# A change to a kernel

A Trainium2 kernel in raw Bass. Each change is traced through the code before it is run; then its result is given, and at the end why.

## The inputs

From the reference program:

~~~python
D_MODEL = 1024
BATCH = 1
SEQ = 512
DEPTH = 2
GRID_W = 64
CTX_LEN = 256
N_MIXERS = 2
CHUNK_A = 128
D_A = 2 * D_MODEL
GROUPS_A = 8
RET_HEADS = 4
RET_DK = D_MODEL // RET_HEADS
RET_DV = 2 * RET_DK
RET_CHUNK = 128
QK_W = RET_HEADS * RET_DK
V_W = RET_HEADS * RET_DV
B_IN_W = 2 * QK_W + 3 * V_W
ROPE_BASE = 10000.0
D_FF = 4 * D_MODEL
LN_EPS = 1e-5
DN_ALPHA = (2 * DEPTH) ** 0.25
DN_BETA = (8 * DEPTH) ** -0.25
N_A_LAYERS = (DEPTH + 1) // 2
N_B_LAYERS = DEPTH // 2
kernel_name = 'hybrid_gmlp_retention_deepnorm_dit'
_drawn_inputs = setup_inputs
def setup_inputs(seed: int = 0) -> dict:
    key = jax.random.key(seed)
    ks = jax.random.split(key, 26)
    f32 = jnp.float32
    def nrm(k, shape, scale=1.0):
        return jax.random.normal(k, shape, f32) * scale
    h_idx = jnp.arange(RET_HEADS, dtype=f32)
    decay_base = -(5.0 + h_idx) * jnp.log(2.0)
    return {
        'x': nrm(ks[0], (BATCH, SEQ, D_MODEL)),
        'c': nrm(ks[1], (BATCH, D_MODEL)),
        'ctx': nrm(ks[2], (BATCH, CTX_LEN, D_MODEL)),
        'c_ctx': nrm(ks[3], (D_MODEL,)),
        'ada_w': nrm(ks[4], (DEPTH, D_MODEL, 6 * D_MODEL), D_MODEL ** -0.5),
        'ada_b': nrm(ks[5], (DEPTH, 6 * D_MODEL), 0.02),
        'ln1_g': 1.0 + nrm(ks[6], (DEPTH, D_MODEL), 0.02),
        'ln1_b': nrm(ks[7], (DEPTH, D_MODEL), 0.02),
        'ln2_g': 1.0 + nrm(ks[8], (DEPTH, D_MODEL), 0.02),
        'ln2_b': nrm(ks[9], (DEPTH, D_MODEL), 0.02),
        'ffn_w1': nrm(ks[10], (DEPTH, D_MODEL, D_FF), D_MODEL ** -0.5),
        'ffn_w2': nrm(ks[11], (DEPTH, D_FF, D_MODEL), D_FF ** -0.5 * DN_BETA),
        'a_w_in': nrm(ks[12], (N_A_LAYERS, D_MODEL, 2 * D_A), D_MODEL ** -0.5),
        'a_b_in': nrm(ks[13], (N_A_LAYERS, 2 * D_A), 0.02),
        'a_ln_g': 1.0 + nrm(ks[14], (N_A_LAYERS, D_A), 0.02),
        'a_ln_b': nrm(ks[15], (N_A_LAYERS, D_A), 0.02),
        'a_w_s': nrm(ks[16], (N_A_LAYERS, GROUPS_A, CHUNK_A, CHUNK_A), CHUNK_A ** -0.5),
        'a_b_s': 1.0 + nrm(ks[17], (N_A_LAYERS, GROUPS_A, CHUNK_A), 0.02),
        'a_w_out': nrm(ks[18], (N_A_LAYERS, D_A, D_MODEL), D_A ** -0.5 * DN_BETA),
        'b_w_in': nrm(ks[19], (N_B_LAYERS, D_MODEL, B_IN_W), D_MODEL ** -0.5),
        'b_decay': jnp.broadcast_to(decay_base, (N_B_LAYERS, 2, RET_HEADS)) + nrm(ks[20], (N_B_LAYERS, 2, RET_HEADS), 0.05),
        'b_w_out': nrm(ks[21], (N_B_LAYERS, V_W, D_MODEL), V_W ** -0.5 * DN_BETA),
    }
def setup_inputs(seed=0):
    import zlib
    import numpy as np
    out = dict(_drawn_inputs(seed))
    spreads = {}
    factors = {'a_b_in': 8.0, 'a_ln_g': 8.0, 'a_ln_b': 8.0, 'a_b_s': 8.0}
    for name, (base, spread) in spreads.items():
        noise = np.random.default_rng([zlib.crc32(name.encode()), seed]).standard_normal(out[name].shape)
        drawn = base * np.exp(spread * noise) if base else spread * noise
        out[name] = jnp.asarray(drawn.astype(out[name].dtype))
    for name, factor in factors.items():
        out[name] = (out[name] * factor).astype(out[name].dtype)
    return out
~~~

## The kernel

This version passes the check below. Parts that the changes do not touch are left out, as marked.

~~~python
import math
from contextlib import ExitStack
import concourse.bass as bass
from concourse import mybir
F32 = mybir.dt.float32
F32R = mybir.dt.float32r
ACT = mybir.ActivationFunctionType
ALU = mybir.AluOpType
P = 128
D = 1024
KC = D // P
LAT, CTX = 4, 2
TILES0 = LAT + CTX
# ... lines 14 to 19 left out
HEADS, DK, DV = 4, 256, 512
CH = 4
PIECES_A = 2048 // 512
PIECES_F = 4096 // 512
UNIT = 1024
RAW, SPL = 4, 2
# ... lines 26 to 41 left out
def _blocks(order, unit, half1, swept, phase=None):
    out = []
    early = [(f"ln0.{kc}", ln_at(phase, 0, kc)[0], "AD"[kc % 2]) for kc in range(LN_EARLY[phase])] if phase else []
    if phase in ("ln0a", "ln0b"):
# ... lines 46 to 59 left out
def _mod(group, units, rows=None):
# ... lines 61 to 111 left out
GATES = [(1, 0, True), (6, 2, True), (5, 4, True), (3, 6, True), (7, 6, True), (2, 0, False), (4, 6, False)]
# ... lines 113 to 115 left out
    for q, b, _ in products:
# ... lines 117 to 128 left out
     dict(units=8, stage=2 * CH, full=2 * CH, add=2 * TILES0)),
    ("gmlpz", 1, _GMLP + _blocks(LN_ORDER["ln0a"], 4, HALF1["gmlpz"], TILES0 - 1, "ln0a"),
     dict(units=8, stage=2 * CH, full=2 * CH, add=2 * TILES0)),
# ... lines 132 to 135 left out
     dict(units=8, splits=CH + len(PRODUCTS0), stage=2 * CH, full=6, add=2 * TILES0)),
# ... lines 137 to 139 left out
     dict(units=20, splits=12 + 2 * len(GATES), stage=18, full=16, add=2 * LAT)),
# ... lines 141 to 145 left out
     dict(units=8, stage=CH, full=CH)),
# ... lines 147 to 159 left out
BASE = {}
_sum = dict.fromkeys(PER["v"], 0)
for _n in ORDER:
    BASE[_n] = dict(_sum)
# ... lines 164 to 166 left out
def count(kind, phase, i, j):
    return i * PER[phase][kind] + (BASE[phase][kind] + j + 1)
def before(kind, phase, i=0):
    return i * PER[phase][kind] + BASE[phase][kind]
def step_of(phase, i, label):
    return count("step", phase, i, [s[0] for s in STEPS[phase]].index(label))
# ... lines 173 to 175 left out
def drained(phase, i, label):
    steps = STEPS[phase]
    at = [s[0] for s in steps].index(label)
    who = steps[at][2]
    mine = [s[0] for s in steps if s[2] == who]
    for order in OTHER_ORDER.get(phase, ()):
        if label in order:
            first = min(mine.index(x) for x in order)
# ... lines 184 to 189 left out
def occupants(phase, i, label):
    steps = STEPS[phase]
    at = [s[0] for s in steps].index(label)
# ... lines 193 to 197 left out
    if not (isinstance(i, int) and i == 0) and not implied(phase, label):
        same = [s for s in steps if s[1] == bank][-1]
        who, value = drained(phase, i, same[0])
# ... lines 201 to 209 left out
def build(nc, w_units, mod0_units, mod1_units, xT_d, x_d, ctx_d, cols_d, cvec_d, wsT_d, bs_d, bv_d, ln_d, decay_d, dist_d, rope_d,
          small_d, out_d):
    keep = ExitStack()
    with keep:
        def sem(name):
            return keep.enter_context(nc.semaphore(name))
        def sb(name, shape, dt=F32, scope=keep):
            return scope.enter_context(nc.sbuf_tensor(name, shape, dt))
        hT_hi = sb("hT_hi", [P, KC, TOK0], F32R)
        hT_lo = sb("hT_lo", [P, KC, TOK0], F32R)
        raw = sb("raw", [P, RAW, UNIT])
# ... lines 221 to 224 left out
        stage = sb("stage", [P, 2, 512])
# ... lines 226 to 286 left out
        lnbc0 = sb("lnbc0", [P, 2, D], scope=at_norm)
# ... lines 288 to 315 left out
        gx21, gx22, gx11 = (sb(f"gx{x}", [P, UNIT], scope=at_gates) for x in ("21", "22", "11"))
# ... lines 317 to 336 left out
        w_in = [sem(f"w_in{s}") for s in range(RAW)]
# ... lines 338 to 347 left out
        t_base0 = [sem(f"t_base0_{x}") for x in range(4)]
        t_sum0 = [sem(f"t_sum0_{x}") for x in range(4)]
# ... lines 350 to 357 left out
        shifted0 = sem("shifted0")
# ... lines 359 to 369 left out
        mode_in = [[sem(f"mode_in{x}_{g}") for g in range(len(MOD_LOADS[x]))] for x in range(EIGHTHS)]
# ... lines 371 to 378 left out
        lo_done = sem("lo_done")
# ... lines 380 to 384 left out
        stage_lo = sem("stage_lo")
# ... lines 386 to 400 left out
        res_mul = sem("res_mul")
        res_base = sem("res_base")
        res_added = sem("res_added")
        lnbc_scaled = sem("lnbc_scaled")
# ... lines 405 to 419 left out
        mod_used = sem("mod_used")
        mod0_used = sem("mod0_used")
# ... lines 422 to 427 stand in the diff
        def res(t):
            return res_lat[:, t, :] if t < LAT else res_ctx[:, t - LAT, :]
        def gate_of(t):
            return gate_lat if t < LAT else gate_ctx
        def unit_in(phase, i, k):
            if phase in ("heads", "headz"):
                return head_unit_in(i + (HEADS - 1 if phase == "headz" else 0), k)
# ... lines 435 to 466 stand in the diff
              "headz": {OUT + 1 + n: xw1[n] for n in range(3)},
              "ffn1z": {0: [x[:, :] for x in in_scr], 1: (w_hi[:, 0, :], w_lo[:, 0, :]), 2: (w_hi[:, 1, :], w_lo[:, 1, :]),
                        3: [x[:, :] for x in in_v1], 4: [x[:, :] for x in in_scr], 5: xw1[0], 6: xw1[1], 7: xw1[2]},
              "ffn0a": {1: [x[:, :] for x in in_mod1], 2: [x[:, :] for x in in_s4]},
              "heads": {1: [x[:, :] for x in in_s4], 2: [x[:, :] for x in in_mod1]},
# ... lines 472 to 475 left out
        def halves_of(phase, k, i=0):
# ... lines 477 to 489 left out
        B11, B12, B22, B21 = range(4)
        T3, T1, T2, T4 = range(4)
        S3, S1, S2, S4 = range(4)
        BLOCK_RAW = {CH: B11, CH + 2: B21, CH + 6: B22}
        BLOCK_SUM = {CH + 1: T3, CH + 3: T4, CH + 4: T1, CH + 5: T2}
        UNIT_OF = (0, 2, 3, 1)
# ... lines 496 to 501 left out
        first, second = slice(0, KC // 2), slice(KC // 2, KC)
        t_first, t_second = slice(0, HALF0), slice(HALF0, TOK0)
        OPERANDS0 = {1: (hT_hi[:, first, t_first], hT_lo[:, first, t_first]), 6: (s2_hi, s2_lo), 5: (s1_hi, s1_lo), 3: (s4_hi, s4_lo),
                     7: (hT_hi[:, first, t_second], hT_lo[:, first, t_second]), 2: (hT_hi[:, second, t_first], hT_lo[:, second, t_first]),
                     4: (hT_hi[:, second, t_second], hT_lo[:, second, t_second])}
# ... lines 507 to 513 stand in the diff
        GATE_OPERANDS = {1: (hT_hi[:, first, g_first], hT_lo[:, first, g_first]),
                         6: (kcs(s_y[:, 0, :]), kcs(s_y[:, 1, :])), 5: (kcs(s_gs[:, 0, :]), kcs(s_gs[:, 1, :])),
                         3: (kcs(s_q[:, 0, :]), kcs(s_q[:, 1, :])), 7: (kcs(s_q[:, 0, :]), kcs(s_q[:, 1, :])),
# ... lines 517 to 562 left out
        def ln_stage(phase, m, w):
            if m < 2:
                return stage[:, m, 0:w]
            if phase == "ln1a":
                return ln_st1[:, m - 2, 0:w]
            return ln_st0[:, m - 2, 0:w]
# ... lines 569 to 575 stand in the diff
        BWD_AT = [1536, 2048, 1664, 1024]
        XN_V = PIECES_A * TILES0
        XN_BASE = {"ln0a": XN_V, "ln0b": XN_V + 5, "ln1a": XN_V + 10}
        NB_BASE = {"ln0a": 0, "ln0b": 5, "ln1a": 10}
        XL_BASE = {"ln0a": 0, "ln0b": 1, "ln1a": 2}
# ... lines 581 to 612 left out
        block = keep.enter_context(nc.Block())
        @block.sync
        def _(sp):
            def weights(u, i=0, per=0):
                if u >= RAW:
                    more = BASE["ffn1a"]["splits"] - BASE["ffn1a"]["units"] if u >= BASE["ffn1a"]["units"] else 0
                    sp.wait_ge(lo_done, i * per + (u - RAW + 1 + more))
                sp.dma_start(raw[:, u % RAW, :], w_units[i * per + u]).then_inc(w_in[u % RAW], 16)
            def mods_q(q, n):
                sp.wait_ge(pe_step, mod_done("v0", 0, 2 * (q - 2) + 1, n))
                s = KC * (q % 2) + n
                unit = mod0_units[KC * (q // 2) + n].rearrange("p (b h c) -> p b h c", b=2, h=2)[:, :, q % 2, :]
                sp.dma_start(mod_q[s].rearrange("p (b c) -> p b c", b=2), unit).then_inc(modq_in[s], 16)
# ... lines 626 to 745 left out
            def piece_loads(p):
                at, split = BASE["ffn0"]["units"] + 8 * p, before("splits", *piece0(p))
# ... lines 748 to 768 left out
                sp.wait_ge(t_sum0[T4], 16 * (p + 1))
# ... lines 770 to 806 left out
            def head_loads(h):
                phase, i = head_at(h)
                at, split = BASE["heads"]["units"] + 20 * h, before("splits", phase, i)
# ... lines 810 to 858 stand in the diff
            sp.wait_ge(pe_step, step_of("headz", 0, "ob0"))
            load_lnbc(lnbc1, 4)
            sp.wait_ge(dve_drain, drained("headz", 0, "down1.0")[1])
            load_gate(3, 1)
            def load_base(p, x):
                if p:
                    sp.wait_ge(lo_done, before("splits", "ffn1", p - 1) + T_SPLIT[x] + 1)
                sp.dma_start(wsum[:, x, :], w_units[BASE["ffn1"]["units"] + 8 * p + CH + UNIT_OF[T_BASE[x]]]).then_inc(t_base[x], 16)
            for u in range(at + 2, at + 6):
                weights(u)
            sp.wait_ge(pe_step, step_of("ffn1a", 0, "up3.0"))
# ... lines 870 to 873 left out
            for p in range(PIECES_F - 2):
                at, split = BASE["ffn1"]["units"] + 8 * p, before("splits", "ffn1", p)
# ... lines 876 to 878 left out
                for x in range(4):
                    sp.wait_ge(lo_done, split + x + 1)
                    load(at + 9 if x == B12 else at + CH + UNIT_OF[x], x)
                sp.wait_ge(lo_done, split + CH + 1)
# ... lines 883 to 885 left out
                sp.wait_ge(lo_done, split + CH + 3)
# ... lines 887 to 890 left out
                sp.wait_ge(lo_done, split + CH + NPROD)
                load(at + 10, B22)
            for k in range(CH):
                sp.wait_ge(lo_done, before("splits", "ffn1z") + k + 1)
# ... lines 895 to 908 left out
        def _(pe):
            def free(phase, i, label):
                for who, value in occupants(phase, i, label):
                    pe.wait_ge(DRAIN[who], value)
# ... lines 913 to 950 left out
            def down(phase, i, k0, tiles, a_hi, a_lo, ready, late=None, rows=None, columns=None, rows1=None, columns1=None):
                for half in range(2):
                    for q in range(2):
# ... lines 954 to 968 left out
                        if late and half == 0:
                            first, last_t = late[:-1], late[-1]
# ... lines 971 to 1091 left out
            def ln(phase, g, kcs):
                t0, t1 = LN_GROUPS[phase][g]
                if g == 0:
                    pe.wait_ge(xn_ready, XN_BASE[phase] + (t1 - t0))
                else:
                    pe.wait_ge(xn_ready, XN_BASE[phase] + LN_ACT[phase])
                    pe.wait_ge(xn_last, XL_BASE[phase] + len(LN_ORDER[phase]) - LN_ACT[phase])
                for kc in kcs:
                    free(ln_in(phase, g, kc), 0, f"ln{g}.{kc}")
                    b, at = ln_at(phase, g, kc)
                    for t in range(t0, t1):
                        last = nc.tensor.transpose(bank[b][:, at + (t - t0) * P:at + (t - t0 + 1) * P],
                                                   res(t)[:, kc * P:(kc + 1) * P], ident[:, :])
                    last.then_inc(pe_step, 1)
# ... lines 1106 to 1441 left out
            def ffn1(phase, p, first=False):
# ... lines 1443 to 1446 left out
                def ready(c, t):
                    if t == 0:
                        pe.wait_ge(stage_lo, count("stage", phase, p, c))
# ... lines 1450 to 1453 left out
            def strassen(p):
                for c in range(CH):
                    feature_unit("ffn1", p, c, [(f"up{c}.0", 0, TOKL)])
                for n, (q, b, opens) in enumerate(PRODUCTS):
                    pe.wait_ge(lo_done, before("splits", "ffn1", p) + CH + n + 1)
                    pe.wait_ge(stage_lo, count("stage", "ffn1", p, n))
# ... lines 1460 to 1477 left out
        @block.scalar
        def _(act):
            def split_hi(phase, i, k, used):
                if isinstance(i, int) and count("units", phase, i, k) > TOTAL["units"]:
                    return
# ... lines 1483 to 1490 stand in the diff
                    act.wait_ge(pe_step, used)
                nc.scalar.activation(halves_of(phase, k, i)[0], raw[:, s, :], ACT.Copy).then_inc(hi_done, 1)
            def stage_split(phase, i, j, out, width):
                q = BASE[phase]["stage"] + j
# ... lines 1495 to 1498 left out
            def used_unit(phase, i, k):
                return step_of(phase, i, UNIT_END[phase][k])
            def block_hi(p, n):
# ... lines 1502 to 1507 left out
                else:
                    s, value = unit_in("ffn1", p, CH + BLOCK_RAW[n] if n >= CH else n)
                    act.wait_ge(w_in[s], value)
# ... lines 1511 to 1513 left out
            def block0_hi(p, n):
                phase, i = piece0(p)
                if n in SUM0_OF:
                    act.wait_ge(t_sum0[SUM0_OF[n]], 16 * (p + 1))
                    src = wsum0[:, SLOT0[SUM0_OF[n]], :]
                else:
                    s, value = unit_in(phase, i, UNIT0_OF[n])
                    act.wait_ge(w_in[s], value)
# ... lines 1522 to 1527 left out
            def ffn0(p):
# ... lines 1529 to 1534 left out
                def relu(j):
                    act.wait_ge(pe_step, step_of(phase, i, f"q2.{j}"))
                    act.wait_ge(stage_lo, count("stage", phase, i, 4 + j) - 2)
# ... lines 1538 to 1622 left out
            def ln(phase):
                def normalise(n):
                    t = LN_ORDER[phase][n]
                    act.wait_ge(nbias_ready, NB_BASE[phase] + n + 1)
                    nc.scalar.activation(res(t), res(t), ACT.Identity, bias=nbias[:, n:n + 1], scale=rstd[:, t:t + 1])\
                        .then_inc(xn_ready, 1)
                for n in range(min(LN_ACT[phase], LAT)):
                    normalise(n)
                act.wait_ge(col_ready, COL_READY[phase])
                scale, shift = COLS[phase]
                for g, (t0, t1) in enumerate(LN_GROUPS[phase]):
                    v, w = (0 if t0 < LAT else 1), (t1 - t0) * P
                    for kc in range(0, KC, 2):
                        m = (KC * g + kc) // 2
                        odd = kc + 1
                        if m == 2 and LN_ACT[phase] > LAT:
                            normalise(LAT)
                        act.wait_ge(pe_step, step_of(ln_in(phase, g, odd), 0, f"ln{g}.{odd}"))
                        act.wait_ge(stage_lo, BASE[phase]["stage"])
                        b, at = ln_at(phase, g, kc)
                        nc.scalar.activation(ln_stage(phase, m, w), bank[b][:, at:at + w], ACT.Identity,
                                             bias=shift[:, kc, v:v + 1], scale=scale[:, kc, v:v + 1])\
                            .then_inc(act_drain, 1)
                        b, at = ln_at(phase, g, odd)
                        nc.scalar.activation(hT_hi[:, odd, t0 * P:t1 * P], bank[b][:, at:at + w], ACT.Identity,
                                             bias=shift[:, odd, v:v + 1], scale=scale[:, odd, v:v + 1])\
                            .then_inc(stage_hi, 1)
                        act.wait_ge(act_drain, drained(ln_in(phase, g, kc), 0, f"ln{g}.{kc}")[1])
                        nc.scalar.activation(hT_hi[:, kc, t0 * P:t1 * P], ln_stage(phase, m, w), ACT.Copy)\
                            .then_inc(stage_hi, 1)
                act.wait_ge(stage_lo, BASE[phase]["stage"] + 2 * KC)
# ... lines 1654 to 1790 left out
            def operand1_hi(n):
                _, src, out = SUMS1[n]
                act.wait_ge(s_sum0, 4 + n + 1)
                nc.scalar.activation(out[:, 0, :], src[:, :], ACT.Copy).then_inc(s_hi0, 1)
            def head(phase, i, h, first=False):
# ... lines 1796 to 1820 left out
                        .then_inc(exp_done, 1)
                for t in range(TILES0):
# ... lines 1823 to 1829 stand in the diff
                        .then_inc(act_drain, 1)
                def gate_split(n):
                    split_hi(phase, i, GATE + n, step_of(phase, i, f"s{TILES0 - 1}") if n < 4 else used_unit(phase, i, GATE + n - 4))
# ... lines 1833 to 1883 left out
                split_hi(phase, i, OUT, used_unit(phase, i, OUT - 2))
                gate(2, "g4.0")
                gate(3, "g4.1")
                if phase == "heads":
                    split_hi(phase, i, OUT + 1, used_unit(phase, i, OUT - 1))
                else:
                    for k in range(OUT + 1, OUT + 4):
                        split_hi(phase, i, k, step_of(phase, i, "g2.1"))
                    split_hi("ffn1a", 0, 0, used_unit(phase, i, OUT - 1))
                for t in reversed(range(LAT)):
                    act.wait_ge(pe_step, step_of(phase, i, f"y{t}"))
                    nc.scalar.activation(act_hi1[:, :, t * P:(t + 1) * P],
                                         bank[4 + t][:, :].rearrange("p (a b) -> p a b", a=CH), ACT.Copy)\
                        .then_inc(psum_hi, 1)
                    if phase == "headz" and t == 1:
                        split_hi("ffn1a", 0, 1, step_of(phase, i, "ob0"))
                if phase == "headz":
                    split_hi("ffn1a", 0, 2, None)
                if phase == "heads":
                    for k in range(OUT + 2, OUT + 6):
                        split_hi(phase, i, k, used_unit(phase, i, k - 2))
            head("heads", 0, 0, True)
            with nc.scalar.Fori(1, HEADS - 1) as h:
                head("heads", h, h)
            head("headz", 0, HEADS - 1)
# ... lines 1909 to 1917 left out
            def scale_part(t, c, step):
                act.wait_ge(end_step, step)
                act.wait_ge(rstd_ready, BASE_STAT["ln1b"] + t + 1)
                nc.scalar.activation(res(t)[:, c], res(t)[:, c], ACT.Copy, scale=rstd[:, t:t + 1]).then_inc(scaled, 1)
# ... lines 1922 to 1934 left out
        def _(dve):
# ... lines 1936 to 1940 left out
            def split_lo(phase, i, k):
                if isinstance(i, int) and count("units", phase, i, k) > TOTAL["units"]:
                    return
                dve.wait_ge(hi_done, count("splits", phase, i, k))
                s, _ = unit_in(phase, i, k)
                hi, lo = halves_of(phase, k, i)
                tt(lo, raw[:, s, :], f32(hi), ALU.subtract).then_inc(lo_done, 1)
            def stage_lo_part(phase, i, j, out, hi, width):
# ... lines 1949 to 1953 left out
                tt(out, src, f32(hi), ALU.subtract).then_inc(stage_lo, 1)
            def stage_slot(phase, i, j, width):
# ... lines 1956 to 1958 left out
                dve.wait_ge(stage_lo, count("stage", phase, i, j) - 2)
# ... lines 1960 to 2028 left out
                e = BASE[phase]["add"] + half * tiles + t
                dve.wait_ge(pe_step, step_of(phase, i, f"down{half}.{t}"))
                if not (isinstance(i, int) and e + i * PER[phase]["add"] < 2):
                    dve.wait_ge(res_added, count("add", phase, i, half * tiles + t) - 2)
# ... lines 2033 to 2242 left out
            def gate_sum(a, half, done):
                dve.wait_ge(dve_drain, drained("ffn1", PIECES_F - 3, "q3.1")[1])
                if done:
                    dve.wait_ge(combined[a - 1], 16)
                g = gate_lat[:, half * 512:(half + 1) * 512].unsqueeze(1).to_broadcast([P, 2, 512])
                if a == NEG21:
                    stt(whole(a), whole(a), -1.0, g, ALU.mult, ALU.mult).then_inc(fold_mul, 1)
                else:
                    tt(whole(a), whole(a), g, ALU.mult).then_inc(fold_mul, 1)
# ... lines 2252 to 2508 left out
            def mod_product(n):
# ... lines 2510 to 2515 left out
                unit = mod1[:, n % SLOTS_M1, :]
# ... lines 2517 to 2534 left out
            def gate_unit(k):
                slot, value = unit_in("ffn1z", 0, k)
                dve.wait_ge(w_in[slot], value)
                half = (k - CH) // 2
                w = raw[:, slot, :].rearrange("p (a b) -> p a b", a=2)
                tt(w, w, gate_lat[:, half * 512:(half + 1) * 512].unsqueeze(1).to_broadcast([P, 2, 512]), ALU.mult)\
                    .then_inc(gated, 1)
# ... lines 2542 to 2548 left out
            def ffn(phase, i, groups, width, a_hi, a_lo, tiles):
                for c in range(CH):
# ... lines 2551 to 2570 left out
                    if phase == "ffn0a":
                        if c == 0:
                            dve.wait_ge(stage_lo, before("stage", "ffn0a"))
                            dve.wait_ge(lnbc_scaled, 1)
# ... lines 2575 to 2580 left out
                        for t in ((0,), (1, 2), (3, 4), (5,))[c]:
                            tt(res(t), res(t), lnbc0[:, 0, :], ALU.mult).then_inc(res_mul, 1)
# ... lines 2583 to 2587 left out
                if phase == "ffn0a":
# ... lines 2589 to 2604 left out
                    dve.wait_ge(shifted0, 16 * TILES0)
# ... lines 2606 to 2622 left out
            down_blocks("ffn0z", "ln0b", lambda: mod1_columns("ffn0z", 0))
            ln_split("ln0b", {1: lambda: second_half("ffn0z", 5, "ln0b")}, {2: lambda: normalise("ln0b", 5)})
            dve.wait_ge(act_drain, before("A", "heads"))
            dve.wait_ge(gate_in, 80)
            dve.wait_ge(rope_in, 16)
# ... lines 2628 to 2633 stand in the diff
                _, src, out = SUMS1[n]
                dve.wait_ge(s_hi0, 4 + n + 1)
                tt(out[:, 1, :], src[:, :], f32(out[:, 0, :]), ALU.subtract).then_inc(s_lo0, 1)
            def head(phase, i, h, first=False):
# ... lines 2638 to 2654 left out
                if not first:
                    split_lo(phase, i, 2)
                split_lo(phase, i, 3)
# ... lines 2658 to 2684 stand in the diff
                    dve.wait_ge(s_sum0, 4 + 3)
                    tt(kcs(gx22[:, :]), kcs(gx11[:, :]), f32(hT_hi[:, second, g_first]), ALU.add).then_inc(x_whole, 1)
# ... lines 2687 to 2778 left out
                def y_low(t):
                    dve.wait_ge(psum_hi, h * 10 + (TILES0 + LAT - t))
                    tt(act_lo1[:, :, t * P:(t + 1) * P], bank[4 + t][:, :].rearrange("p (a b) -> p a b", a=CH),
                       f32(act_hi1[:, :, t * P:(t + 1) * P]), ALU.subtract).then_inc(dve_drain, 1)
                for n, t in enumerate(reversed(range(LAT))):
# ... lines 2784 to 2796 left out
                    if t == 0:
                        y_low(1)
                    dve.wait_ge(rstd_ready, h * 8 + (BASE_STAT["heads"] + LAT + n + 1))
# ... lines 2800 to 2812 stand in the diff
            head("heads", 0, 0, True)
            with nc.vector.Fori(1, HEADS - 1) as h:
                head("heads", h, h)
            columns("ln1a", 1, 3, 4, 4, 1)
# ... lines 2817 to 2819 left out
            dve.wait_ge(act_drain, before("A", "ffn1a"))
# ... lines 2821 to 2827 left out
        def _(pool):
            gt = nc.gpsimd.tensor_tensor
            def power(phase, i, n, s):
                done = BASE_STAT[phase] + n + 1
                if not isinstance(i, int) or i:
                    done = i * 8 + done
                pool.wait_ge(var_ready, done)
                gt(rstd[:, s:s + 1], veps[:, s:s + 1], mhalf, ALU.pow).then_inc(rstd_ready, 1)
            def add_one(phase, i, half, t, tiles):
# ... lines 2837 to 2839 left out
                if e >= 2 * tiles or not isinstance(i, int):
                    pool.wait_ge(res_added, count("add", phase, i, j) - 2 * tiles)
                r = res(t)[:, half * 512:(half + 1) * 512]
                gt(r, r, gy[:, e % 2, :], ALU.add).then_inc(res_added, 1)
# ... lines 2844 to 2847 left out
            def add_blocks(phase, ln_phase, adds):
                order = LN_ORDER[ln_phase]
                def add_block(j):
# ... lines 2851 to 2855 left out
                    gt(r, r, gy[:, e % 2, :], ALU.add).then_inc(res_added, 1)
                for j in range(adds):
                    if j == 2 * LAT + 2:
                        power(ln_phase, 0, LAT, order[LAT])
                    add_block(j)
# ... lines 2861 to 2876 stand in the diff
                for h in range(2):
                    for t in range(tiles):
                        c = slice(h * 512, (h + 1) * 512)
                        gt(res(t)[:, c], res(t)[:, c], lnbc[:, 0, c], ALU.mult).then_inc(res_mul, 1)
            def weight_sum0(p, x):
                out = wsum0[:, SLOT0[x], :]
                if x == T4:
                    phase, i = piece0(p)
                    pool.wait_ge(lo_done, count("splits", phase, i, 1))
                    s, value = unit_in(phase, i, B21)
                    pool.wait_ge(w_in[s], value)
                    other = raw[:, s, :]
                else:
                    pool.wait_ge(t_base0[x], 16 * (p + 1))
                    if x == T2:
                        pool.wait_ge(t_sum0[T1], 16 * (p + 1))
                        other = wsum0[:, SLOT0[T1], :]
# ... lines 2894 to 2902 stand in the diff
                for t in range(TILES0):
                    pool.wait_ge(dve_drain, drained(phase, i, f"down{half}.{t}")[1])
                    nc.gpsimd.dma_start(res(t)[:, half * 512:(half + 1) * 512], gy_slots[t], accum_op=ALU.add)\
# ... lines 2906 to 2910 left out
            for t in range(TILES0):
                nc.gpsimd.tensor_scalar(res(t), res(t), ALPHA, None, ALU.mult).then_inc(res_base, 1)
            pool.wait_ge(pool_const, 2)
            for t in range(TILES0):
                power("v", 0, t, t)
            pool.wait_ge(res_base, BASE_RES["ln0a"])
            for phase, i in A_PIECES[:-1]:
                add(phase, i, TILES0)
# ... lines 2919 to 2925 stand in the diff
            add0(-1, 1)
            for p in range(PIECES_F - 1):
                weight_sum0(p, T4)
                if p < PIECES_F - 2:
                    for x in (T1, T3, T2):
                        weight_sum0(p + 1, x)
                    add0(p, 0)
                    add0(p, 1)
# ... lines 2934 to 2962 stand in the diff
            for h in range(HEADS - 1):
                head_sums(h)
                add("heads", h, LAT)
            head_sums(HEADS - 1)
            pool.wait_ge(y_step, 8 * HEADS)
            add_blocks("headz", "ln1a", 2 * LAT)
            ln_scale("ln1a", 2, lnbc1, LAT)
            pool.wait_ge(res_mul, BASE_MUL["ln1b"])
            nc.gpsimd.memset(acc[:, :, :, :], 0.0).then_inc(acc_zero, 1)
            def shift_by_dma():
                pool.wait_ge(res_added, before("add", "ffn1"))
                for t in range(LAT):
                    nc.gpsimd.dma_start(res(t), lnbc1[:, 1, :], accum_op=ALU.add).then_inc(shifted, 16)
            def weight_sum(p, x):
                pool.wait_ge(t_base[x], 16 * (p + 1))
                if x == T2:
                    pool.wait_ge(t_sum[T1], 16 * (p + 1))
                if x == T4:
                    pool.wait_ge(t_sum[T2], 16 * (p + 1))
                at = BASE["ffn1"]["units"] + 8 * p + CH
                other = (w_units[at + UNIT_OF[B22]], w_units[at + UNIT_OF[B12]], wsum[:, T1, :], wsum[:, T2, :])[x]
                nc.gpsimd.dma_start(wsum[:, x, :], other, accum_op=ALU.add).then_inc(t_sum[x], 16)
# ... lines 2985 to 2994 left out
            pool.wait_ge(dve_drain, drained("ffn1", PIECES_F - 3, "q3.1")[1])
            for a in (1, 3, 2):
                nc.gpsimd.dma_start(acc[:, a, :, :], acc[:, 4, :, :], accum_op=ALU.add).then_inc(combined[a - 1], 16)
# ... lines 2998 to 3020 left out
def kernel(**inputs):
# ... lines 3022 to 3036 left out
    def units():
        w_in, w_out = a["a_w_in"][0], a["a_w_out"][0]
# ... lines 3039 to 3043 left out
        w_in, w_out = a["b_w_in"][0], a["b_w_out"][0]
# ... lines 3045 to 3092 left out
~~~

## The check

Each version is built for the chip and then run in the instruction-level simulator with its race detector on. The run must end, and the outputs must be finite and agree with the reference within bounds. A version can fail by a data race, a semaphore race, a deadlock, NaN or inf, wrong values, a read of memory that it has not written, or a refusal by the build. The simulator fills memory that was never written with NaN and refuses most reads of bytes that still belong to an earlier tile. The race detector takes semaphore waits and drains, with what follows from them, as order. Queue order serves between TensorE's matmuls and transposes, except in the row-tile case below; on another engine it does not order a compute instruction's write after an earlier compute instruction's read, whatever the distance. It also counts as data races, when nothing orders them, two engines on one PSUM bank and 32-partition quadrant, reads included; two matmuls from different row tiles of one tiling mode into one bank and quadrant; and two Pool instructions in which different Q7 cores both read or both write the same 16 partitions, the cores being counted from each operand's start partition. A wait on an engine's compute instruction covers its earlier compute instructions. Most reads of SBUF or PSUM bytes last written under another tensor's name are refused, padding included.

## Change 1, to the kernel above

~~~diff
--- before.py
+++ after.py
@@ -422,6 +422,7 @@
         modg_in = [sem(f"modg_in{s}") for s in range(SLOTS_G)]
         COLS = {"ln0a": (colS, colB), "ln0b": (colS, colB), "ln1a": (colS1, colB1)}
         rows_d = nc.dram_tensor("gate_rows_d", (4, 2, D), F32).ap()
+        weight_sums_d = nc.dram_tensor("weight_sums_d", (HEADS, 4, 2, P, UNIT), F32).ap()
         sums_d = nc.dram_tensor("sums_d", (4, P, 2, UNIT), F32).ap()
         DRAIN = {"A": act_drain, "D": dve_drain}
         N_CONST = 16 * 2
@@ -435,32 +436,24 @@
             u = BASE[phase]["units"] + k
             value = 16 * (u // RAW + 1) + i * (16 * PER[phase]["units"] // RAW)
             if ORDER.index(phase) > ORDER.index("headz"):
-                value += 16 * HEADS * (HEAD_LOADS.count(u % RAW) - 20 // RAW)
+                value += 16 * HEADS * (HEAD_SLOTS.count(u % RAW) - 20 // RAW)
             if u % RAW == 1:
                 value -= 16 * (i if phase == "ffn1" else PIECES_F - 2 if phase == "ffn1z" else 0)
                 if ORDER.index(phase) >= ORDER.index("ffn0"):
                     value -= 16 * (i + k // CH if phase == "ffn0" else PIECES_F - 2 + k // CH if phase == "ffn0z" else PIECES_F - 1)
             return u % RAW, value
         N_HEAD = 12 + 2 * len(GATES)
-        HEAD_SLOTS = [0, 1, 2, 3] * 2 + [0, 1, 2, 3, 0, 1, 2, 3, 0, 1, 0, 1, 2, 3] + [0, 1, 2, 3]
+        HEAD_SLOTS = [0, 1, 2, 3] * 2 + [n % RAW for n in range(2 * len(GATES) + 4)]
         GATE = 8
         OUT = GATE + 2 * len(GATES)
-        HEAD_SUMS = {GATE + 2 * n + j: {6: 2, 5: 1, 7: 1, 4: 3}[q] for n, (q, _, _) in enumerate(GATES) if q in (6, 5, 7, 4) for j in range(2)}
-        HEAD_LOADS = [-1 if n in HEAD_SUMS else slot for n, slot in enumerate(HEAD_SLOTS)]
-        BASES0, SUMS0 = [PIECES_F - 1, PIECES_F - 1, PIECES_F - 1, 0], PIECES_F - 1
-        SUMS_HEAD = [sum(x for n, x in HEAD_SUMS.items() if HEAD_SLOTS[n] == slot) for slot in range(RAW)]
         def head_unit_in(h, k):
             n = k % N_HEAD
             slot = HEAD_SLOTS[n]
-            value = 16 * (BASE["heads"]["units"] // RAW + HEAD_LOADS[:n + 1].count(slot))
-            value += 16 * HEAD_LOADS.count(slot) * (k // N_HEAD)
+            value = 16 * (BASE["heads"]["units"] // RAW + HEAD_SLOTS[:n + 1].count(slot))
+            value += 16 * HEAD_SLOTS.count(slot) * (k // N_HEAD)
             if slot == 1:
                 value -= 16 * (PIECES_F - 1)
-            return slot, h * (16 * HEAD_LOADS.count(slot)) + value
-        def head_sum_in(h, k):
-            slot = HEAD_SLOTS[k]
-            value = SUMS0 + sum(x for n, x in HEAD_SUMS.items() if n <= k and HEAD_SLOTS[n] == slot)
-            return t_sum0[slot], h * (16 * SUMS_HEAD[slot]) + 16 * value
+            return slot, h * (16 * HEAD_SLOTS.count(slot)) + value
         xw0 = [(xw0_hi[:, n, :], xw0_lo[:, n, :]) for n in range(3)]
         xw1 = [(xw1_hi[:, n, :], xw1_lo[:, n, :]) for n in range(3)]
         XW = {"gmlpz": {5 + n: xw0[n] for n in range(3)}, "ffn0z": {8 + n: xw0[n] for n in range(3)},
@@ -507,7 +500,11 @@
         SLO = {5: 1, 7: 2, 6: 3, 3: 4}
         RESULTS0 = [(0, 0), (1, 0), (0, 1), (1, 1), (2, 0), (3, 0), (2, 1), (3, 1)]
         gy_slots = [rbuf[:, 0, :], rbuf[:, 1, :], gy[:, 0, :], gy[:, 1, :], stage[:, 0, :], stage[:, 1, :]]
-        GATE_UNITS = {"B11": (12, 13), "B21": (14, 15), "B12": (8, 9), "B22": (10, 11)}
+        GATE_UNITS = {"B11": 12, "B21": 14, "B12": 8, "B22": 10}
+        BASES0 = {T3: PIECES_F - 1, T1: PIECES_F - 1, T2: PIECES_F - 1, T4: 0}
+        SUMS0 = PIECES_F - 1
+        GATE_WEIGHT_SUM = {6: T2, 5: T1, 7: T3, 4: T4}
+        GATE_BLOCK = {1: "B11", 3: "B22", 2: "B21"}
         g_first, g_second = slice(0, 2 * P), slice(2 * P, TOKL)
         def kcs(ap):
             return ap.rearrange("p (k t) -> p k t", k=KC // 2)
@@ -569,7 +566,7 @@
         def mod_done(phase, i, g, n):
             return step_of(phase, i, f"rows{g}" if n == KC - 1 else f"mod{g}.{n}")
         BASE_RES = {"start": 0, "ln0a": TILES0, "ln0b": TILES0, "ln1a": TILES0 + LAT}
-        BASE_MUL = {"ln0a": 0, "ln0b": TILES0, "ln1a": TILES0 + 2 * LAT, "ln1b": TILES0 + 4 * LAT}
+        BASE_MUL = {"ln0a": 0, "ln0b": TILES0, "ln1a": TILES0 + LAT, "ln1b": TILES0 + 3 * LAT}
         BASE_STAT = {"v": 0, "ln0a": TILES0, "ln0b": 2 * TILES0, "heads": 3 * TILES0,
                      "ln1a": 3 * TILES0 + 8 * HEADS, "ln1b": 3 * TILES0 + 8 * HEADS + LAT}
         FWD_AT = [1024, 1536, 1920, 2176]
@@ -810,49 +807,59 @@
                 def plain(k, n, slot):
                     sp.wait_ge(lo_done, split + n + 1)
                     load(at + k, slot)
-                def base(k, n, slot):
-                    sp.wait_ge(lo_done, split + n + 1)
-                    sp.dma_start(raw[:, slot, :], w_units[at + k]).then_inc(t_base0[slot], 16)
+                def base(x, block):
+                    k = at + GATE_UNITS[block]
+                    sp.dma_start(weight_sums_d[h, x], w_units[k:k + 2]).then_inc(t_base0[x], 16)
+                def gate_unit(n):
+                    sp.wait_ge(lo_done, split + (GATE + n - 4) + 1)
+                    q = GATES[n // 2][0]
+                    if q in GATE_WEIGHT_SUM:
+                        x = GATE_WEIGHT_SUM[q]
+                        sp.wait_ge(t_sum0[x], 16 * (SUMS0 + h + 1))
+                        unit = weight_sums_d[h, x, n % 2]
+                    else:
+                        unit = w_units[at + GATE_UNITS[GATE_BLOCK[q]] + n % 2]
+                    sp.dma_start(raw[:, n % RAW, :], unit).then_inc(w_in[n % RAW], 16)
                 def sum_out(x, tile):
                     sp.wait_ge(s_lo0, 4 + SUMS1_AT[x])
                     sp.dma_start(sums_d[x], tile[:, :, :].bitcast(F32)).then_inc(s_out, 16)
                 def sum_in(x, tile):
                     sp.dma_start(tile[:, :, :].bitcast(F32), sums_d[x]).then_inc(s_in[x], 16)
+                base(T1, "B11")
+                base(T2, "B22")
                 for n in range(RAW):
                     plain(4 + n, n, n)
+                base(T3, "B12")
+                base(T4, "B21")
                 if h:
                     sp.wait_ge(pe_step, step_of(*head_at(h - 1), "y0"))
                     sum_in(S2, s_y)
                     sum_in(S1, s_gs)
-                for n in range(2):
-                    plain(GATE_UNITS["B11"][n], 4 + n, n)
-                base(GATE_UNITS["B12"][0], 6, 2)
+                gate_unit(0)
+                gate_unit(1)
+                gate_unit(2)
                 if not h:
                     sum_out(S1, s_gs)
-                base(GATE_UNITS["B12"][1], 7, 3)
+                gate_unit(3)
                 if not h:
                     sum_out(S3, s_pa[S3])
                     sum_out(S2, s_y)
                     sum_out(S4, s_pa[S4])
-                for n in range(2):
-                    base(GATE_UNITS["B12"][n], GATE + n, n)
+                gate_unit(4)
+                gate_unit(5)
                 sp.wait_ge(s_out, 64)
                 sp.wait_ge(pe_step, step_of(phase, i, f"s{TILES0 - 1}"))
                 sum_in(S4, s_q)
-                for n in range(2):
-                    plain(GATE_UNITS["B22"][n], GATE + 2 + n, 2 + n)
-                for n in range(2):
-                    base(GATE_UNITS["B12"][n], GATE + 4 + n, n)
-                for n in range(2):
-                    base(GATE_UNITS["B12"][n], GATE + 6 + n, 2 + n)
-                for n in range(2):
-                    plain(GATE_UNITS["B21"][n], GATE + 8 + n, n)
+                for n in range(6, 14):
+                    gate_unit(n)
+                plain(16, GATE + 10, 2)
                 sp.wait_ge(pe_step, step_of(phase, i, "g3.1"))
                 sum_in(S3, s_q)
+                plain(17, GATE + 11, 3)
+                plain(18, GATE + 12, 0)
+                plain(19, GATE + 13, 1)
                 for n in range(RAW):
-                    plain(16 + n, GATE + 10 + n, n)
-                for n in range(RAW):
-                    plain(20 + n, OUT + n, n)
+                    plain(20 + (n + 2) % RAW, OUT + n, (n + 2) % RAW)
             for h in range(HEADS):
                 head_loads(h)
             at = BASE["ffn1a"]["units"] + 2
@@ -1483,8 +1490,6 @@
                 s, value = unit_in(phase, i, k)
                 if phase == "ffn1z" and k >= CH:
                     act.wait_ge(gated, k - CH + 1)
-                elif phase in ("heads", "headz") and k in HEAD_SUMS:
-                    act.wait_ge(*head_sum_in(i + (HEADS - 1 if phase == "headz" else 0), k))
                 else:
                     act.wait_ge(w_in[s], value)
                 if used is not None:
@@ -1823,7 +1828,7 @@
                     act.wait_ge(pe_step, step_of(phase, i, f"v{t}"))
                     nc.scalar.activation(v_hi[:, t, :], bank[t][:, :], ACT.Copy).then_inc(psum_hi, 1)
                 split_hi(phase, i, GATE + 1, used_unit(phase, i, 7))
-                act.wait_ge(res_base, BASE_RES["ln0b"] + LAT)
+                act.wait_ge(shifted0, 16 * (TILES0 + LAT))
                 for t in range(TILES0):
                     act.wait_ge(pe_step, step_of(phase, i, f"s{t}"))
                     nc.scalar.activation(scr[:, t, :], bank[[6, 7, 4, 5, 6, 7][t]][:, :], ACT.Copy)\
@@ -2628,6 +2633,8 @@
             dve.wait_ge(dec_in, 32)
             dve.wait_ge(lg_dve, 6)
             first_k = first
+            def scale_residual(t):
+                tt(res(t), res(t), lnbc0[:, 0, :], ALU.mult).then_inc(res_mul, 1)
             def operand1_sum(out, a, b):
                 tt(out[:, :], a[:, :], b[:, :], ALU.subtract).then_inc(s_sum0, 1)
             def operand1_lo(n):
@@ -2658,27 +2665,35 @@
                 rotate(0, ("q0", 4), ("q1", 5), 1.0, 0, 0)
                 for d in range(2):
                     stage_lo_part(phase, i, d, q_lo[:, d, :], q_hi[:, d, :], TOKL)
+                if first:
+                    dve.wait_ge(lnbc_scaled, 2)
+                    dve.wait_ge(stage_lo, before("stage", "heads"))
+                    scale_residual(0)
                 split_lo(phase, i, 4)
                 for d in range(2):
                     dve.wait_ge(pe_step, step_of(phase, i, f"kc{d}"))
                     ts(stage_slot(phase, i, 2 + d, CTX * P), bank[2 + d][:, 0:CTX * P], DK ** -0.5, None, ALU.mult)\
                         .then_inc(dve_drain, 1)
                     stage_lo_part(phase, i, 2 + d, k_lo[:, d, TOKL:TOK0], k_hi[:, d, TOKL:TOK0], CTX * P)
+                if first:
+                    scale_residual(1)
                 split_lo(phase, i, 5)
+                if first:
+                    scale_residual(2)
+                    scale_residual(3)
                 rotate(1, ("k0", 6), ("k1", 7), DK ** -0.5, 4, 2)
                 for d in range(2):
                     stage_lo_part(phase, i, 4 + d, k_lo[:, d, 0:TOKL], k_hi[:, d, 0:TOKL], TOKL)
                 if first:
-                    dve.wait_ge(stage_lo, before("stage", "heads"))
-                    dve.wait_ge(res_base, BASE_RES["ln0b"] + LAT)
+                    dve.wait_ge(shifted0, 16 * (TILES0 + LAT))
                     whole_operand(kcs(gx21[:, :]), first_k, g_second)
                     whole_operand(kcs(gx22[:, :]), second, g_second)
                     whole_operand(kcs(gx11[:, :]), first_k, g_first)
                     dve.wait_ge(x_whole, 7)
                     operand1_sum(gx22, gx21, gx22)
-                    operand1_sum(gx21, gx11, gx21)
                 split_lo(phase, i, 6)
                 if first:
+                    operand1_sum(gx21, gx11, gx21)
                     operand1_lo(0)
                     operand1_lo(1)
                     operand1_sum(gx11, gx22, gx11)
@@ -2800,13 +2815,12 @@
                     dve.wait_ge(dve_drain, drained(phase, i, f"ob{t}")[1])
                     stt(y[:, t, :], rbuf[:, n % 2, :], rstd[:, 4 + t:5 + t], y[:, t, :], ALU.mult, ALU.add)\
                         .then_inc(y_step, 1)
-                    if phase == "headz" and t == 3:
-                        split_lo(phase, i, OUT + 2)
-                        split_lo(phase, i, OUT + 3)
-                        split_lo("ffn1a", 0, 0)
+                y_low(0)
                 if phase == "headz":
+                    split_lo(phase, i, OUT + 2)
+                    split_lo(phase, i, OUT + 3)
+                    split_lo("ffn1a", 0, 0)
                     split_lo("ffn1a", 0, 1)
-                y_low(0)
                 if phase == "heads":
                     down(phase, i, OUT, LAT)
                     split_lo(phase, i, OUT + 5)
@@ -2861,16 +2875,6 @@
                     if j in range(2, 2 * LAT + 2, 2):
                         power(ln_phase, 0, j // 2 - 1, order[j // 2 - 1])
                 power(ln_phase, 0, len(order) - 1, order[-1])
-            def ln(phase, k, lnbc, tiles):
-                pool.wait_ge(lnbc_scaled, k + 1)
-                pool.wait_ge(stage_lo, before("stage", phase) + 2 * KC)
-                for t in range(tiles):
-                    for h in range(2):
-                        c = slice(h * 512, (h + 1) * 512)
-                        gt(res(t)[:, c], res(t)[:, c], lnbc[:, 0, c], ALU.mult).then_inc(res_mul, 1)
-                        pool.wait_ge(res_mul, BASE_MUL[phase] + 2 * t + h + 1)
-                        last = gt(res(t)[:, c], res(t)[:, c], lnbc[:, 1, c], ALU.add)
-                    last.then_inc(res_base, 1)
             def ln_scale(phase, k, lnbc, tiles):
                 pool.wait_ge(lnbc_scaled, k + 1)
                 pool.wait_ge(stage_lo, before("stage", phase) + 2 * KC)
@@ -2894,9 +2898,9 @@
                     else:
                         out, other = two(out), up_block(p, B22 if x == T3 else B12)
                 nc.gpsimd.dma_start(out, other, accum_op=ALU.add).then_inc(t_sum0[x], 16)
-            def shift_by_dma0():
-                for t in range(TILES0):
-                    pool.wait_ge(res_mul, BASE_MUL["ln0a"] + t + 1)
+            def shift_by_dma0(phase, tiles):
+                for t in range(tiles):
+                    pool.wait_ge(res_mul, BASE_MUL[phase] + t + 1)
                     nc.gpsimd.dma_start(res(t), lnbc0[:, 1, :], accum_op=ALU.add).then_inc(shifted0, 16)
             def add0(p, half):
                 phase, i = piece0(p) if p >= 0 else ("ffn0a", 0)
@@ -2919,7 +2923,7 @@
             add_blocks("gmlpz", "ln0a", 2 * TILES0)
             weight_sum0(0, T1)
             weight_sum0(0, T2)
-            shift_by_dma0()
+            shift_by_dma0("ln0a", TILES0)
             pool.wait_ge(shifted0, 16 * TILES0)
             add0(-1, 0)
             weight_sum0(0, T3)
@@ -2934,29 +2938,24 @@
             for t in range(TILES0):
                 pool.wait_ge(gy_added[t], 16 * 2 * (PIECES_F - 1))
             add_blocks("ffn0z", "ln0b", 2 * TILES0)
-            ln("ln0b", 1, lnbc0, LAT)
-            pool.wait_ge(res_base, BASE_RES["ln1a"])
-            def gate_sum(h, slot, blocks, bases, parts=0, only=None):
+            shift_by_dma0("ln0b", LAT)
+            pool.wait_ge(shifted0, 16 * (TILES0 + LAT))
+            def gate_sum(h, x):
                 at = BASE["heads"]["units"] + 20 * h
-                for n, block in enumerate(blocks):
-                    if only is not None and n not in only:
-                        continue
-                    for j in range(2):
-                        if n:
-                            pool.wait_ge(t_sum0[slot + j], 16 * (SUMS0 + SUMS_HEAD[slot + j] * h + parts + n))
-                        else:
-                            pool.wait_ge(t_base0[slot + j], 16 * (BASES0[slot + j] + 2 * h + bases))
-                        nc.gpsimd.dma_start(raw[:, slot + j, :], w_units[at + GATE_UNITS[block][j]], accum_op=ALU.add)\
-                            .then_inc(t_sum0[slot + j], 16)
+                pool.wait_ge(t_base0[x], 16 * (BASES0[x] + h + 1))
+                if x in (T2, T4):
+                    y = T1 if x == T2 else T2
+                    pool.wait_ge(t_sum0[y], 16 * (SUMS0 + h + 1))
+                    other = weight_sums_d[h, y]
+                else:
+                    k = at + GATE_UNITS["B12" if x == T1 else "B22"]
+                    other = w_units[k:k + 2]
+                nc.gpsimd.dma_start(weight_sums_d[h, x], other, accum_op=ALU.add, max_dma_last_dim=8192)\
+                    .then_inc(t_sum0[x], 16)
             def head_sums(h):
-                gate_sum(h, 2, ["B11", "B22"], 1)
-                gate_sum(h, 0, ["B11"], 1)
-                gate_sum(h, 0, ["B22"], 2)
-                gate_sum(h, 2, ["B11", "B22", "B21"], 2, 2, (0, 1))
-                for t in range(2):
-                    power("heads", h, t, t)
-                gate_sum(h, 2, ["B11", "B22", "B21"], 2, 2, (2,))
-                for t in range(2, LAT):
+                for x in (T1, T2, T3, T4):
+                    gate_sum(h, x)
+                for t in range(LAT):
                     power("heads", h, t, t)
                 for n, t in enumerate(reversed(range(LAT))):
                     power("heads", h, LAT + n, 4 + t)
~~~

### Trace

1. Hunks, in order.
   - `weight_sums_d`: new DRAM scratch, [HEADS,4,2,P,UNIT].
   - `HEAD_SLOTS` becomes 8 entries plus `n % RAW` for 18. `HEAD_LOADS`, `HEAD_SUMS` and `head_sum_in` go, and `unit_in` and `head_unit_in` count all slots in `w_in`.
   - `GATE_UNITS`, `BASES0` and `SUMS0` are redefined, and `GATE_WEIGHT_SUM` and `GATE_BLOCK` are added.
   - `BASE_MUL`: ln1a 14→10, ln1b 22→18.
   - Sync `head_loads`: sums are based in DRAM, gate units are read from there, and the OUT and next-head loads take slots 2, 3, 0, 1.
   - ACT `split_hi` loses the `head_sum_in` wait, and the `scr` writes wait on `shifted0`.
   - DVE: `scale_residual` is added, one `operand1_sum` moves, and in headz `y_low(0)` and the splits of OUT+2, OUT+3 and ffn1a 0 move.
   - Pool: `ln` is removed, `shift_by_dma0` takes a phase, `gate_sum` works in DRAM.

2. Do the sums keep their values? Formerly q6 = B12+B11+B22, q5 = B12+B11, q7 = B12+B22, q4 = all four. Now T1 = B11+B12 (q5), T2 = B22+T1 (q6), T3 = B12+B22 (q7), T4 = B21+T2 (q4). The blocks match. Units 8,9 / 10,11 / 12,13 / 14,15 are adjacent, so `w_units[k:k+2]` and `weight_sums_d[h, x]` are both (2,128,1024).

3. Are the DRAM accumulates ordered? The base signals `t_base0[x]`, and Pool waits `16 * (BASES0[x] + h + 1)`: h=0 gives 128 for T1, T2 and T3 and 16 for T4; h=3 gives 176 and 64. T2 and T4 wait on the sum they read. Sync reads after `t_sum0[x]` reaches `16 * (SUMS0 + h + 1)`, that is 128 at h=0. Each h has its own bytes, and the base of h+1 is issued after sync has waited for the sum of h, so no two increments share one wait. Full counts are awaited, as the Trainium skill's page "DMA: Bandwidth & Descriptors" asks for an accumulate. How the builder treats `max_dma_last_dim=8192` is not printed.

4. Residual path. `res_mul` gets 6 in ffn0a, then 4 from `scale_residual` (values 7 to 10), then 8 from `ln_scale` up to 18. `BASE_MUL` agrees with 6, 10 and 18. `shift_by_dma0("ln0b", LAT)` waits on 7..10 and brings `shifted0` to 160, and ACT, DVE and Pool all wait `16 * (TILES0 + LAT)` = 160. The four scalings come before DVE's own wait on 160, so no cycle arises there. With `ln` gone, `res_base` ends at 6; the printed remaining wait is `BASE_RES["ln0a"]` = 6. The producer of `lnbc_scaled` is left out.

5. `operand1_sum(gx21, gx11, gx21)` now follows `split_lo(phase, i, 6)`. If ACT ran the hi part for that sum before splitting unit 6, this would lock. The ACT lines are left out, so nothing is concluded.

6. Slot counts. New `HEAD_SLOTS` hold slots 0 and 1 seven times and slots 2 and 3 six times. Loads per head for slot 0: unit 4, gates 0,4,8,12, unit 18, unit 20 = 7. Slot 1: unit 5, gates 1,5,9,13, unit 19, unit 21 = 7. Slot 2: unit 6, gates 2,6,10, unit 16, unit 22 = 6; slot 3 likewise. The `w_in` values are consistent.

7. Slot reuse at the end of a head. GATE = 8 and OUT = 22. OUT sits in slot 2, OUT+1 in 3, OUT+2 in 0, OUT+3 in 1. The last loop is `plain(20 + (n + 2) % RAW, OUT + n, (n + 2) % RAW)`:
   - n=0: unit 22, slot 2, after split OUT.
   - n=1: unit 23, slot 3, after OUT+1.
   - n=2: unit 20, slot 0, after `lo_done` ≥ split + OUT + 2 + 1, the lo split of OUT+2.
   - n=3: unit 21, slot 1, after the lo split of OUT+3.
   
   Formerly unit 20 needed only the split of OUT. For headz, units 20 and 21 are ffn1a's units 0 and 1.

8. Can those splits happen in time in headz? ACT splits the hi halves of OUT+1..OUT+3, then runs `split_hi("ffn1a", 0, 0, used_unit(phase, i, OUT - 1))`. The unit is in range, so there is no early return, and `act.wait_ge(w_in[s], value)` with s=0 needs the load of unit 20. The value counts that load: it is the 28th slot-0 load issued in the head loads, 7 per head over 4 heads. Only after it does ACT enter `for t in reversed(range(LAT))`, whose copies raise `psum_hi`.

9. DVE in headz. `y_low(t)` waits `psum_hi, h * 10 + (TILES0 + LAT - t)`. `psum_hi` rises 10 per head: six for v and four for y. `y_low(0)` at h=3 needs 40, the last y copy. In the new order `y_low(0)` comes first and only then `split_lo(phase, i, OUT + 2)`. The old code made that split inside the loop after t == 3, and `y_low(1)` inside the loop already needs 39, which is also behind ACT's ffn1a split.

10. The cycle: DVE waits in a `y_low` for a y copy by ACT. ACT waits on `w_in[0]` for unit 20. Sync waits at n=2 for `lo_done` to count OUT+2. That split stands on DVE behind `y_low(0)`. `lo_done` is incremented in order by DVE's splits and no earlier split of OUT+2 remains, since its only headz call was moved. Each queue is in order, so no timing escapes it.

11. Would phase "heads" lock as well? There ACT splits OUT+1 before its y copies and OUT+2..OUT+5 after them. Unit 19 (OUT+3) is loaded after GATE+13, and `y_low(0)` then needs nothing beyond OUT+1. Heads 0 to 2 get through on the printed lines.

12. `sum_in(S3, s_q)` now sits behind the split of GATE+10. Its hi part needs its own load and the q3 product, GATE+6. The DVE lines are left out; no cycle shows.

13. Weighing: the sums, counters and residual path hold as printed. The three-engine wait cycle in headz is certain on every schedule and comes before any output, so the forecast is a deadlock, whether found at build or when the simulator stops.

Verdict before the run: it deadlocks (chance of passing: 4 in 100).

### Result

The version deadlocked.

~~~text
DeadlockException: Deadlock detected!
simulate(): machine quiescent with 23 timeline(s) still parked — deadlock:
  core 0 I-13650: parked on SemWait { wait: SyncWait { sync_type: semaphore, id: 100, ant_name: Some("w_in0"), wait_mode: sem_ge_imm, wait_value: Some(912), wait_reg: None }, receive_overhead_ns: 4 }
  core 0 I-17882: parked on SemWait { wait: SyncWait { sync_type: semaphore, id: 235, ant_name: Some("psum_hi"), wait_mode: sem_ge_imm, wait_value: Some(37), wait_reg: None }, receive_overhead_ns: 7 }
  core 0 I-19482: parked on SemWait { wait: SyncWait { sync_type: semaphore, id: 226, ant_name: Some("var_ready"), wait_mode: sem_ge_imm, wait_value: Some(50), wait_reg: None }, receive_overhead_ns: 35 }
  core 0 I-876: parked on SemWait { wait: SyncWait { sync_type: semaphore, id: 209, ant_name: Some("lo_done"), wait_mode: sem_ge_imm, wait_value: Some(236), wait_reg: None }, receive_overhead_ns: 0 }
  core 0 I-9865: parked on SemWait { wait: SyncWait { sync_type: semaphore, id: 212, ant_name: Some("dve_drain"), wait_mode: sem_ge_imm, wait_value: Some(473), wait_reg: None }, receive_overhead_ns: 29 }
[cut]
~~~

## Trying a fix

Step 10 found this cycle: ACT parks on `w_in0` 912, sync on `lo_done` 236, DVE on `psum_hi` 37, already `y_low(3)`. One repair frees ACT's y copies from units 20 and 21: move both `ffn1a` hi splits behind them, keeping the new DVE order; `t == 1` holds the same slip.

~~~diff
--- before.py
+++ after.py
@@ -1895,5 +1895,4 @@
                     for k in range(OUT + 1, OUT + 4):
                         split_hi(phase, i, k, step_of(phase, i, "g2.1"))
-                    split_hi("ffn1a", 0, 0, used_unit(phase, i, OUT - 1))
                 for t in reversed(range(LAT)):
                     act.wait_ge(pe_step, step_of(phase, i, f"y{t}"))
@@ -1901,7 +1900,7 @@
                                          bank[4 + t][:, :].rearrange("p (a b) -> p a b", a=CH), ACT.Copy)\
                         .then_inc(psum_hi, 1)
-                    if phase == "headz" and t == 1:
-                        split_hi("ffn1a", 0, 1, step_of(phase, i, "ob0"))
                 if phase == "headz":
+                    split_hi("ffn1a", 0, 0, used_unit(phase, i, OUT - 1))
+                    split_hi("ffn1a", 0, 1, step_of(phase, i, "ob0"))
                     split_hi("ffn1a", 0, 2, None)
                 if phase == "heads":
~~~

All four y copies now precede any wait for units 20 and 21. DVE can finish `y_low(0)` and split OUT+2 and OUT+3; sync then loads both units and ACT splits them. The order of `hi_done` increments and the PE waits stay as they were, so no count changes. The left-out PE lines could still need an `ffn1a` split earlier, and the deadlock may have hidden a race in the new DRAM sums or residual path. A pass is more likely. Chance of passing: 77 in 100.

The patched version passed the check.

The pass confirms that ACT's four y copies no longer wait for units 20 and 21. It also shows that the left-out PE lines need no `ffn1a` split earlier, and that no race was hidden. The patch cures the fault and gives up an overlap: two `ffn1a` hi splits can no longer run ahead of y copies. Tying 236 to this Sync wait, and 912 to ACT's wait for unit 20, rests on left-out counts, so those two matches are likely only; the cycle itself follows from the printed lines. The patched version was not run on a chip.

## Why change 1 failed

The deciding rule is program order: each engine runs its waits in the order of the code, so a wait holds back all that the engine has behind it. The Trainium skill's page "Trainium Architecture — The Big Picture" gives each engine one instruction stream of its own and hardware semaphores between them, so a chip should hang too (not run).

The earlier kernel loaded unit 20 after the split of OUT, and split OUT+2 inside DVE's loop, after t == 3.

The trace in hindsight. Steps 8 to 10 decided it, and they hold. The message narrows step 10's "a `y_low`" to t = 3, earlier than the 39 and 40 worked out in step 9. The counts recheck: 7, 7, 6 and 6 loads per head, and `res_mul` at 6, 10 and 18. Steps 4, 5 and 12 left points open on omitted lines. The patched version changes none of those lines, so its pass settles steps 5 and 12 as no deadlock in the simulator, along with the accepted `max_dma_last_dim=8192` of step 3.

To carry over. When a change, such as a slot rotation, makes a load wait for a later split, list what the consuming engine does after its wait for that load, and check that the split is not queued behind any of it on the other engine, above all where the same change moves that split.
